# A change to a kernel

A Trainium2 kernel in Tile. Each change is traced through the code before it is run; then its result is given, and at the end why.

## The inputs

From the reference program:

~~~python
D_MODEL = 1024
BATCH = 1
SEQ = 512
DEPTH = 1
MIX_WIDTH = 512
FOX_HEAD_DIM = 64
FOX_HEADS = MIX_WIDTH // FOX_HEAD_DIM
FOX_BLOCK = 128
HGRN_KEY_DIM = 64
HGRN_HEADS = MIX_WIDTH // HGRN_KEY_DIM
HGRN_VAL_DIM = MIX_WIDTH // HGRN_HEADS
HGRN_CHUNK = 64
RWKV_HEAD_DIM = 64
RWKV_HEADS = MIX_WIDTH // RWKV_HEAD_DIM
RWKV_DECAY_RANK = 64
RWKV_ICLR_RANK = 64
RWKV_VRES_RANK = 32
RWKV_GATE_RANK = 128
RWKV_LN_EPS = 64e-5
N_BRANCH = 3
D_FF = 2816
CONV_WIDTH = 3
NORM_EPS = 1e-6
MASK_VALUE = -1e30
LOG_FLOOR = 1e-30
FOX_SIZES = (MIX_WIDTH, MIX_WIDTH, MIX_WIDTH, FOX_HEADS)
HGRN_SIZES = (MIX_WIDTH, MIX_WIDTH, MIX_WIDTH, MIX_WIDTH)
RWKV_SIZES = (MIX_WIDTH, MIX_WIDTH, MIX_WIDTH, RWKV_DECAY_RANK, RWKV_ICLR_RANK, RWKV_GATE_RANK)
GATE_SIZES = (D_MODEL, D_MODEL, D_MODEL)
GROUP_SIZES = (sum(FOX_SIZES), sum(HGRN_SIZES), sum(RWKV_SIZES), sum(GATE_SIZES))
N_IN = sum(GROUP_SIZES)
kernel_name = 'hybrid_fox_hgrn2_rwkv7_block'
_first_inputs = setup_inputs
~~~

The reference program's inputs, by name, type and shape:

~~~text
x: float32 [1, 512, 1024]
c: float32 [1, 1024]
w_ada: float32 [1, 1024, 6144]
b_ada: float32 [1, 6144]
norm1_g: float32 [1, 1024]
norm2_g: float32 [1, 1024]
w_in: float32 [1, 1024, 8456]
fox_b_f: float32 [1, 8]
fox_q_gain: float32 [1, 64]
fox_k_gain: float32 [1, 64]
hgrn_lb: float32 [1, 512]
hgrn_o_gain: float32 [1, 64]
rwkv_mu: float32 [1, 1792]
rwkv_w0: float32 [1, 512]
rwkv_w2: float32 [1, 64, 512]
rwkv_a0: float32 [1, 512]
rwkv_a2: float32 [1, 64, 512]
rwkv_g2: float32 [1, 128, 512]
rwkv_k_k: float32 [1, 512]
rwkv_k_a: float32 [1, 512]
rwkv_r_k: float32 [1, 8, 64]
rwkv_ln_w: float32 [1, 512]
rwkv_ln_b: float32 [1, 512]
rwkv_vres_down: float32 [0, 1024, 32]
rwkv_vres_mu: float32 [0, 32]
rwkv_v0: float32 [0, 512]
rwkv_v2: float32 [0, 32, 512]
w_branch: float32 [1, 3, 512, 1024]
w_out: float32 [1, 1024, 1024]
w_up: float32 [1, 1024, 5632]
conv_w: float32 [1, 3, 5632]
conv_b: float32 [1, 5632]
w_down: float32 [1, 2816, 1024]
~~~

## The kernel

This version passes the check below. Parts that the changes do not touch are left out, as marked.

~~~python
import math
from contextlib import ExitStack
import concourse.bass as bass
import concourse.tile as tile
from concourse import mybir
from concourse._compat import with_exitstack
F32 = mybir.dt.float32
F32R = mybir.dt.float32r
I32 = mybir.dt.int32
AF = mybir.ActivationFunctionType
ALU = mybir.AluOpType
AX = mybir.AxisListType
PSUM = bass.MemoryType.PSUM
DRAM = bass.MemoryType.DRAM
D, S, W, DFF = 1024, 512, 512, 2816
FOX0, HG0, RW0, GA0 = 0, 1544, 3592, 5384
EXPM = math.exp(-0.5)
CONST_COLS = [("ident", 128), ("gmask0", 128), ("gmask1", 128), ("bones", 128),
              ("hind32", 32), ("half16", 2), ("half32", 2), ("id64", 64), ("sel8", 8), ("i16", 256), ("causal", 512)]
CONST_OFF, _o = {}, 0
for _n, _w in CONST_COLS:
    CONST_OFF[_n] = (_o, _o + _w)
    _o += _w
NCONST = _o
LEVELS = (1, 2, 4, 8, 16, 32)
ROWS = [("b_ada", 48), ("norm1_g", 8), ("norm2_g", 8), ("rwkv_mu", 14), ("rwkv_w0", 4), ("rwkv_a0", 4),
        ("rwkv_k_k", 4), ("rwkv_k_a", 4), ("rwkv_r_k", 4), ("rwkv_ln_w", 4), ("rwkv_ln_b", 4),
        ("hgrn_lb", 4), ("fox_q_gain", 1), ("fox_k_gain", 1), ("hgrn_o_gain", 1), ("fox_b_f", 1)]
ROW_OFF, _o = {}, 0
for _n, _w in ROWS:
    ROW_OFF[_n] = _o
    _o += _w
NROWS = _o
NFIRST = 56
@with_exitstack
def block_kernel(ctx: ExitStack, tc: tile.TileContext, I, out, dbg=None, upto=99):
    nc = tc.nc
    sync, v, s, g, pe = nc.sync, nc.vector, nc.scalar, nc.gpsimd, nc.tensor
    P = 128
    cp = ctx.enter_context(tc.tile_pool(name="c", bufs=1))
    hp = ctx.enter_context(tc.tile_pool(name="h", bufs=1))
    wp = ctx.enter_context(tc.tile_pool(name="w", bufs=3))
    bp = ctx.enter_context(tc.tile_pool(name="b", bufs=1))
    dp = ctx.enter_context(tc.tile_pool(name="d", bufs=1, space=DRAM))
    psm = ctx.enter_context(tc.tile_pool(name="psm", bufs=3, space=PSUM))
    psb = ctx.enter_context(tc.tile_pool(name="psb", bufs=5, space=PSUM))
    NP2 = 62
    WB = (3, 6, 6)
    LO_POOL = 3
    ADAB = 4
    ET = mybir.EngineType
    MAN = None
    LAT = (0.5, 2.5)
    MORDER = (1, 0, 2)
    cnt = [0]
    def nm(n):
        cnt[0] += 1
        return f"{n}_{cnt[0]}"
    def T2(n, shape=(P, 512), dt=F32):
        return bp.tile(list(shape), dt, tag="p2", bufs=NP2, name=nm(n))
    def small(n, shape, bufs=2):
        return bp.tile(list(shape), F32, tag="sm_" + n, bufs=bufs, name=nm(n))
    clk = [0.0]
    def mm(o, lhsT, rhs, start=True, stop=True):
        n = rhs.free_size() if hasattr(rhs, "free_size") else math.prod(rhs.shape[1:])
        if rhs.dtype == F32R:
            clk[0] += n / 2400
        else:
            half = (0.5 if lhsT.shape[0] <= 64 else 1.0) * (0.25 if math.prod(lhsT.shape[1:]) <= 32 else 1.0)
            clk[0] += half * max(0.17, n / 600)
        return pe.matmul(o, lhsT=lhsT, rhs=rhs, start=start, stop=stop)
    def transpose(o, i, idn):
        clk[0] += 0.11 if i.shape[0] > 64 else 0.07
        pe.transpose(o, i, idn)
    avail = {}
    def need(*keys):
        for k in keys:
            while k not in avail:
                yield None
        t = max(avail[k][0] for k in keys) - clk[0]
        if t > 0:
            yield t
        return [avail[k][1] for k in keys]
    def post(key, val, lat=0.0):
        avail[key] = (clk[0] + lat, val)
    def run(streams):
        live = [[gen, 0.0, False] for gen in streams]
        while live:
            done = False
            for st in live:
                if st[1] > clk[0] + 1e-9:
                    continue
                c0, n0 = clk[0], len(avail)
                try:
                    lat = next(st[0])
                except StopIteration:
                    live.remove(st)
                    done = True
                    break
                if lat is None and c0 == clk[0] and n0 == len(avail):
                    continue
                lat = lat or 0.0
                st[1] = clk[0] + (lat * LAT[0] + LAT[1] if lat else 0.0)
                done = True
                break
            if not done:
                later = [st[1] for st in live if st[1] > clk[0] + 1e-9]
                assert later, "streams wait for each other"
                clk[0] = min(later)
    def PSM():
        return psm.tile([P, 512], F32, tag="mm", name=nm("mm"))
    def PSB():
        return psb.tile([P, 512], F32, tag="br", name=nm("br"))
    def dump(name, ap_sb, ap_dram):
        if dbg is not None and name in dbg:
            sync.dma_start(ap_dram(dbg[name]), ap_sb)
    def bc(ap, axis, shape):
        return ap.unsqueeze(axis).broadcast_to(list(shape))
    def as3(t, b):
        return t.rearrange("p (a b) -> p a b", b=b)
    ET = mybir.EngineType
    if MAN:
        ctx.enter_context(tc.manual_schedule(engines=MAN))
    con = cp.tile([P, NCONST], F32, name="con")
    lmask = cp.tile([P, 6, 64], I32, name="lmask")
    last = {}
    def behind(key, emit):
        if key in last:
            with tc.issue_after(last[key]):
                r = emit()
        else:
            r = emit()
        last[key] = r.ins
        return r
    def first_dma(o, i):
        behind("dma", lambda: sync.dma_start(o, i))
    crow = cp.tile([8, P], F32, name="crow")
    first_dma(crow, I["c"].rearrange("l (a b) -> (l a) b", b=P))
    first_dma(con[:, 0:P], I["consts"][:, 0:P])
    def K(n):
        a, b = CONST_OFF[n]
        return con[:, a:b]
    ident = K("ident")
    neghalf = cp.tile([P, 64], F32, name="neghalf")
    g.memset(neghalf, -0.5)
    ones = cp.tile([P, P], F32, name="ones")
    g.memset(ones, 1.0)
    cols = cp.tile([P, NROWS], F32, name="cols")
    def C(n, j=0, k=1):
        o = ROW_OFF[n] + j
        return cols[:, o:o + k]
    def load_rows(names, first):
        q = first_dma if first else g.dma_start
        rows = T2("rows", [P, P])
        if not first:
            g.memset(rows, 0.0)
        base = 0 if first else NFIRST
        for n, w in names:
            o = ROW_OFF[n] - base
            src = I[n]
            if n == "fox_b_f":
                q(rows[o:o + 1, 0:8], src)
            elif w == 1:
                for hh in range(2):
                    q(rows[o:o + 1, hh * 64:hh * 64 + 64], src)
            else:
                src = src.rearrange("l (a b) -> (l a) b", b=128) if n != "rwkv_r_k" else src.rearrange(
                    "l (a e) d -> (l a) (e d)", e=2)
                q(rows[o:o + w, :], src)
        return rows
    def put_rows(rows, first):
        a, b = (0, NFIRST) if first else (NFIRST, NROWS)
        ps = PSB()
        pe.transpose(ps[:, 0:b - a], rows[0:b - a, :], ident[0:b - a, 0:b - a])
        v.tensor_copy(cols[:, a:b], ps[:, 0:b - a])
    modc = cp.tile([P, 48], F32, name="modc")
    def ada_load(j, start=False):
        raws = []
        for k in range(8):
            raw = T2("ada") if start else wp.tile([P, 512], F32, tag="ada", bufs=ADAB, name=nm("ada"))
            (first_dma if start else sync.dma_start)(raw, I["w_ada"][0, k * P:(k + 1) * P, j * 512:(j + 1) * 512])
            raws.append(raw)
        return raws
    rows1 = load_rows(ROWS[2:], False)
    ada_raw = {2: ada_load(2, True)}
    rows0 = load_rows(ROWS[:2], True)
    ada_raw[0] = ada_load(0, True)
    xt = [[T2("x") for _ in range(2)] for _ in range(4)]
    for tt in range(4):
        for hf in range(2):
            first_dma(xt[tt][hf], I["x"][0, tt * P:(tt + 1) * P, hf * 512:(hf + 1) * 512])
    ada_raw[3] = ada_load(3, True)
    w_in = I["w_in"][0]
    first_tiles = [RW0 + 12 * P, RW0 + 4 * P, RW0]
    fraw = []
    for c0 in first_tiles:
        raw = wp.tile([P, 4, P], F32, tag="raw", bufs=WB[0], name=nm("raw"))
        first_dma(raw, w_in[0:512, c0:c0 + P].rearrange("(k p) n -> p k n", p=P))
        fraw.append(raw)
    ada_raw[1] = ada_load(1, True)
    for i, c0 in enumerate(first_tiles):
        raw = wp.tile([P, 4, P], F32, tag="raw", bufs=WB[0], name=nm("raw"))
        first_dma(raw, w_in[512:1024, c0:c0 + P].rearrange("(k p) n -> p k n", p=P))
        fraw.append(raw)
    first_dma(con[:, P:], I["consts"][:, P:])
    first_dma(lmask, I["masks"].rearrange("p (a b) -> p a b", b=64))
    ps0 = PSB()
    pe.transpose(ps0[:, 0:8], crow, ident[0:8, 0:8])
    ccol = small("ccol", [P, 8], 1)
    v.tensor_copy(ccol, ps0[:, 0:8])
    cs = small("cs", [P, 8], 1)
    s.activation(cs, ccol, AF.Sigmoid)
    v.tensor_tensor(out=cs, in0=cs, in1=ccol, op=ALU.mult)
    cb = cp.tile([P, 8, 32], F32, name="cb")
    v.tensor_copy(cb, bc(cs, 2, [P, 8, 32]))
    sel = cp.tile([P, 1], F32, name="sel")
    v.tensor_reduce(out=sel, in_=ident.rearrange("p (a b) -> p a b", b=32)[:, :, 0], axis=AX.X, op=ALU.add)
    def ada_put(j, ps):
        v.tensor_tensor(out=modc[:, 4 * j:4 * j + 4], in0=ps[:, 0:4], in1=C("b_ada", 4 * j, 4), op=ALU.add)
    def ada_first(j):
        ps = PSM()
        for k in range(8):
            q = k % 4
            mm(ps[32 * q:32 * q + 32, :], cb[:, k, :], ada_raw[j][k], k < 4, k >= 4)
        part = T2("adap")
        s.activation(part, ps, AF.Copy)
        ps = PSM()
        for q in range(4):
            last["ada"] = mm(ps[:, q:q + 1], part[:, q * P:(q + 1) * P], sel).ins
        ada_put(j, ps)
    def rstd_of(ss, n, eps, dst, w):
        g.tensor_scalar(out=dst, in0=ss, scalar1=1.0 / n, scalar2=eps, op0=ALU.mult, op1=ALU.add)
        g.tensor_tensor(out=dst, in0=dst, in1=neghalf[:, :w], op=ALU.pow)
    hhi = hp.tile([P, 8, 512], F32R, tag="hhi", name="hhi")
    hlo = hp.tile([P, 8, 512], F32R, tag="hlo", name="hlo")
    def normed(xs):
        ss = small("ss", [P, 2], 4)
        for hf in range(2):
            junk = T2("junk")
            last["sq"] = s.activation(junk, xs[hf], AF.Square, accum_out=ss[:, hf:hf + 1]).ins
        v.tensor_tensor(out=ss[:, 0:1], in0=ss[:, 0:1], in1=ss[:, 1:2], op=ALU.add)
        r = small("r", [P, 1], 4)
        rstd_of(ss[:, 0:1], D, 1e-6, r, 1)
        pair = []
        for hf in range(2):
            t = T2("xn")
            last["xn"] = v.tensor_scalar_mul(t, xs[hf], r).ins
            pair.append(t)
        return pair
    def modulation(sc, gname, sc_j, ks):
        v.scalar_tensor_tensor(out=sc[:, ks], in0=modc[:, sc_j + ks.start:sc_j + ks.stop], scalar=1.0,
                               in1=C(gname, ks.start, ks.stop - ks.start), op0=ALU.add, op1=ALU.mult)
    def turned(xn, tts, k):
        ps = PSB()
        for i, tt in enumerate(tts):
            pe.transpose(ps[:, i * P:(i + 1) * P], xn[tt][k // 4][:, (k % 4) * P:(k % 4 + 1) * P], ident)
        return ps
    def modulated(ps, tts, k, sc, sh_j, hi, lo):
        n = len(tts) * P
        tsl = slice(tts[0] * P, tts[0] * P + n)
        hf32 = T2("hf")
        last["mod"] = s.activation(hf32[:, :n], ps[:, :n], AF.Identity, bias=modc[:, sh_j + k:sh_j + k + 1], scale=sc[:, k:k + 1]).ins
        last["hi"] = v.tensor_copy(hi[:, k, tsl], hf32[:, :n]).ins
        v.tensor_tensor(out=lo[:, k, tsl], in0=hf32[:, :n], in1=hi[:, k, tsl].bitcast(F32), op=ALU.subtract)
    nld = [0]
    def split(raw, shape, leng):
        hi = wp.tile(list(shape), F32R, tag="whi", bufs=WB[1], name=nm("whi"))
        lo = wp.tile(list(shape), F32R, tag="wlo", bufs=WB[2], name=nm("wlo"))
        s.activation(hi, raw, AF.Copy)
        (g if leng == "g" else v).tensor_tensor(out=lo, in0=raw, in1=hi.bitcast(F32), op=ALU.subtract)
        return hi, lo
    def load(src, r0, nr, c0, ncol):
        nld[0] += 1
        sh = [P, nr // P, ncol]
        raw = wp.tile(sh, F32, tag="raw", bufs=WB[0], name=nm("raw"))
        sync.dma_start(raw, src[r0:r0 + nr, c0:c0 + ncol].rearrange("(k p) n -> p k n", p=P))
        return split(raw, sh, "g" if nld[0] % LO_POOL == 0 else "v")
    def load4(src, c0, hf):
        hi, lo = load(src, hf * 512, 512, c0, P)
        return [(hi[:, k, :], lo[:, k, :]) for k in range(4)]
    def load8(src, c0):
        return load4(src, c0, 0) + load4(src, c0, 1)
    def mm3(ps, lh, ll, rh, rl, first, last):
        mm(ps, lh, rh, first, False)
        mm(ps, lh, rl, False, False)
        mm(ps, ll, rh, False, last)
    ALLT = list(range(4))
    put_rows(rows0, True)
    ada_first(2)
    ada_first(0)
    xn = [normed(xt[tt]) for tt in range(4)]
    tps = [turned(xn, ALLT, k) for k in range(4)]
    sc1 = small("sc1", [P, 8], 1)
    modulation(sc1, "norm1_g", 8, slice(0, 4))
    for k in range(4):
        modulated(tps[k], ALLT, k, sc1, 0, hhi, hlo)
    fw = []
    for i, raw in enumerate(fraw[:3]):
        with tc.issue_after(last["sq"]), tc.issue_after(last["hi" if i else "xn"]):
            hi, lo = split(raw, [P, 4, P], "v")
        fw.append([(hi[:, k, :], lo[:, k, :]) for k in range(4)])
    fps = []
    ada_first(3)
    tps = [turned(xn, ALLT, k) for k in range(4, 8)]
    ada_first(1)
    modulation(sc1, "norm1_g", 8, slice(4, 8))
    for k in range(4, 8):
        modulated(tps[k - 4], ALLT, k, sc1, 0, hhi, hlo)
    for i in range(3):
        fps.append(PSM())
        for k in range(4):
            mm3(fps[i], fw[i][k][0], fw[i][k][1], hhi[:, k, :], hlo[:, k, :], k == 0, False)
        with tc.issue_after(last["hi"]), tc.issue_after(last["mod"]):
            hi, lo = split(fraw[3 + i], [P, 4, P], "v")
        fw[i] += [(hi[:, k, :], lo[:, k, :]) for k in range(4)]
    with tc.issue_after(last["ada"]):
        put_rows(rows1, False)
    for k in range(8):
        dump("h", hhi[:, k, :].bitcast(F32), lambda d: d[k * P:(k + 1) * P, :])
    HS = [slice(0, 64), slice(64, 128)]
    def chunk_tokens(src, dst):
        ps = PSB()
        for tt in range(4):
            transpose(ps[:, tt * P:(tt + 1) * P], src[:, tt * P:(tt + 1) * P], ident)
        for par in range(2):
            pv = ps[HS[par]].rearrange("p (c e b) -> p c e b", e=2, b=64)
            for hh in range(2):
                for d in dst:
                    s.activation(d(hh, par), pv[:, :, hh, :], AF.Copy)
    def head_rstd(pss, n, eps, dst):
        v.tensor_scalar(out=dst, in0=pss, scalar1=1.0 / n, scalar2=eps, op0=ALU.mult, op1=ALU.add)
        g.tensor_tensor(out=dst, in0=dst, in1=neghalf[:, :dst.shape[-1]], op=ALU.pow)
    def head_spread(rn):
        rnx = T2("rnx")
        v.tensor_copy(as3(rnx, 64), bc(rn, 2, [P, 8, 64]))
        return rnx
    def head_bcast(rnx):
        psr = PSB()
        for tt in range(4):
            transpose(psr[:, tt * P:(tt + 1) * P], rnx[:, tt * P:(tt + 1) * P], ident)
        return psr
    def head_sums(sqs, sums=None):
        n = len(sqs) * P
        ps = PSB()
        for i, sq in enumerate(sqs):
            for q in range(4):
                mm(ps[32 * q:32 * q + 32, i * P:(i + 1) * P], ones[:, 0:32] if sums else K("hind32"), sq[:, q * P:(q + 1) * P])
# ... lines 348 to 350 left out
        ps = PSB()
        for i in range(len(sqs)):
            transpose(ps[:, i * P:(i + 1) * P], t[:, i * P:(i + 1) * P], ident)
        return ps[:, :n].rearrange("p (i q m) -> p i q m", q=4, m=32)
    lbm = small("lbm", [P, 4])
    lbe = small("lbe", [P, 4])
    lbr = small("lbr", [P, 4])
    lb = small("lb", [P, 4])
    omlb = small("omlb", [P, 4])
    v.tensor_tensor(out=lbm, in0=C("hgrn_lb", 0, 4), in1=C("hgrn_lb", 0, 4), op=ALU.subtract)
    s.activation(lbe, lbm, AF.Exp)
    v.reciprocal(lbr, lbe)
    v.tensor_tensor(out=lbr, in0=lbr, in1=lbe, op=ALU.mult)
    v.tensor_tensor(out=lb, in0=lbr, in1=lbr, op=ALU.subtract)
    v.tensor_scalar(out=omlb, in0=lb, scalar1=-1.0, scalar2=1.0, op0=ALU.mult, op1=ALU.add)
    def split_y(y):
        hi, lo = T2("yhi", dt=F32R), T2("ylo", dt=F32R)
        s.activation(hi, y, AF.Copy)
        g.tensor_tensor(out=lo, in0=y, in1=hi.bitcast(F32), op=ALU.subtract)
        return hi, lo
    def hgrn(gi):
        sig, q = yield from need(("hf", gi), ("hq", gi))
        gate = T2("gate")
# ... lines 374 to 410 left out
        V = T2("V", [P, 8, 64])
# ... lines 412 to 416 left out
        ps = PSB()
# ... lines 418 to 420 left out
        mt = T2("M", [P, 8, 64])
# ... lines 422 to 426 left out
        ps = PSB()
# ... lines 428 to 440 left out
        on = T2("on", [P, 8, 64])
# ... lines 442 to 444 left out
        ps = PSB()
# ... lines 446 to 468 left out
    ncum = dp.tile([2, 8, 512], F32, name="ncum")
# ... lines 470 to 475 left out
        ps = PSB()
# ... lines 477 to 484 left out
        ps = PSB()
# ... lines 486 to 492 left out
        s.activation(nz, nz, AF.Ln, bias=1.0)
# ... lines 494 to 503 left out
    def fox_evac(n, gi, ps):
        raw = T2(n)
        s.activation(raw, ps, AF.Copy)
        post((n, gi), raw, 1.0)
    def fox(gi):
# ... lines 509 to 514 left out
        pss = yield from head_sums(sqs)
# ... lines 516 to 518 left out
        QK = []
# ... lines 520 to 537 left out
        ps = PSB()
        for tt in range(4):
            transpose(ps[:, tt * P:(tt + 1) * P], vc[:, tt * P:(tt + 1) * P], ident)
        V = T2("fv")
# ... lines 542 to 544 left out
        for tt in range(4):
            n = (tt + 1) * P
            PTs, Ls = [], []
            for hh in range(2):
                QT, KT = QK[hh], QK[2 + hh]
                ps = PSB()
                mm(ps[:, :n], QT[:, tt * P:(tt + 1) * P], KT[:, :n])
                L = T2("L")
# ... lines 553 to 570 left out
            for hh in range(2):
# ... lines 572 to 574 left out
                PT = T2("PT")
# ... lines 576 to 593 left out
        raw, hi, lo = T2("w2", [64, 512]), T2("w2h", dt=F32R), T2("w2l", [64, 512], F32R)
# ... lines 595 to 601 left out
    ones64 = cp.tile([P, 64], F32, name="ones64")
# ... lines 603 to 609 left out
        s.activation(t, ps, AF.Identity, scale=omu[:, j:j + 1], bias=0.0)
# ... lines 611 to 632 left out
    def f2(ap):
        return ap.rearrange("p a b -> p (a b)")
    def dview(t, off, dims):
        flat = t if len(t.shape) == 1 else t.rearrange("a b -> (a b)")
        base = flat[0:1]
        return bass.AP(base.tensor, base.offset + off, dims)
    def rwkv_a(gi):
# ... lines 640 to 643 left out
        def lowrank(ps, i):
            mm(ps, w2s[i][0][:, gs], L1[i], True, False)
            mm(ps, w2s[i][1][:, gs], L1[i][0:64, :], False, True)
# ... lines 647 to 649 left out
        s.activation(a, psa, AF.Sigmoid, bias=C("rwkv_a0", gi))
# ... lines 651 to 653 left out
        s.activation(sg, psw, AF.Sigmoid, bias=C("rwkv_w0", gi))
        sq = T2("ksq")
        s.activation(sq, kx, AF.Square, scale=C("rwkv_k_k", gi))
        yield 1.5
        rn = small("rn", [P, 8])
        pss = yield from head_sums([sq])
# ... lines 660 to 673 left out
        s.activation(wx, sg, AF.Exp, scale=-EXPM)
        wi = T2("wi")
        s.activation(wi, cum, AF.Exp, scale=EXPM)
        s.activation(cum, cum, AF.Exp, scale=-EXPM)
# ... lines 678 to 685 left out
        AR, BK = [], []
        for hf in range(2):
# ... lines 688 to 701 left out
        G, BT = [[None, None], [None, None]], []
        Ld = T2("Ld", [P, 8, 64])
        for hf in range(2):
# ... lines 705 to 713 left out
        d1 = dp.tile([8 * 8320], F32, tag="d1", bufs=2, name=nm("d1"))
        for hh in range(2):
            sync.dma_start(dview(d1, hh * 4160, [[64, 64], [8320, 8], [1, 64]]), Ld[HS[hh]])
        lt = T2("lt", [64, 2, 16, 16])
        lam, tmp = lt[:, 0], lt[:, 1]
        sync.dma_start(lam, dview(d1, 0, [[1040, 64], [64, 16], [1, 16]]))
        XZ = T2("XZ", [64, 2, 16, 16])
        X = XZ[:, 0, :, :]
# ... lines 722 to 728 left out
        for hh in range(2):
# ... lines 730 to 733 left out
            bt = T2("BT", [P, 8, 64])
            s.activation(bt, as3(ps, 64), AF.Copy)
            BT.append(bt)
            yield 0.0
        yield 4.0
        for st in range(15):
            n, w = 15 - st, st + 1
            v.tensor_tensor(out=tmp[:, 0:n, 0:w], in0=bc(lam[:, st, st + 1:], 2, [64, n, w]),
                            in1=bc(X[:, st, 0:w], 1, [64, n, w]), op=ALU.mult)
            v.tensor_tensor(out=X[:, st + 1:, 0:w], in0=X[:, st + 1:, 0:w], in1=tmp[:, 0:n, 0:w], op=ALU.subtract)
            yield 0.5
        g.tensor_copy(XZ[:, 1, :, :], X.rearrange("p i j -> p j i"))
        d2 = dp.tile([2, 8 * 2048], F32, tag="d2", bufs=2, name=nm("d2"))
        Xc = T2("Xc", [P, 2, 8, 16])
        for x in range(2):
            sync.dma_start(d2[x].rearrange("(s e) -> s e", e=256), XZ[:, x].rearrange("p i j -> p (i j)"))
            sync.dma_start(Xc[:, x], dview(d2, x * 8 * 2048, [[16, 128], [2048, 8], [1, 16]]))
        UV = [T2("UV", [P, 4, 2, 64]) for _ in range(2)]
        MV = [T2("MV", [P, 4, 2, 64]) for _ in range(2)]
        yield 1.0
        chunk_tokens(vx, [lambda hh, par: UV[par][HS[1 - hh], :, hh, :], lambda hh, par: MV[par][HS[1 - hh], :, hh, :]])
        yield 5.0
        Q = [slice(32 * q, 32 * q + 32) for q in range(4)]
# ... lines 757 to 761 left out
        ps = PSB()
# ... lines 763 to 765 left out
        Y16 = T2("Y16", [P, 8, 32])
        s.activation(Y16, ps[:, 0:256].rearrange("p (c j) -> p c j", j=32), AF.Copy)
        yield 0.6
        ps = PSB()
# ... lines 770 to 774 left out
        XZ32 = T2("XZ32", [P, 2, 8, 32])
        v.tensor_tensor(out=XZ32, in0=XZ16, in1=ps.rearrange("p (x c j) -> p x c j", x=2, j=32), op=ALU.subtract)
        yield 0.8
        Z64 = T2("Z64", [P, 8, 64])
        v.tensor_tensor(out=Z64.rearrange("p c (b j) -> p c b j", b=2), in0=bc(XZ32[:, 1], 2, [P, 8, 2, 32]),
                        in1=K("half32").unsqueeze(1).unsqueeze(3).broadcast_to([P, 8, 2, 32]), op=ALU.mult)
        ps = PSB()
# ... lines 782 to 785 left out
        for hh in range(2):
            s.activation(Y32[Q[2 * hh + 1]], ps[Q[2 * hh + 1], 0:256].rearrange("p (c j) -> p c j", j=32), AF.Copy)
        yield 0.8
        ps = PSB()
# ... lines 790 to 792 left out
        for hh in range(2):
            v.tensor_scalar(out=Z64[Q[2 * hh], :, 32:64], in0=ps[Q[2 * hh], 0:256].rearrange("p (c j) -> p c j", j=32),
                            scalar1=-1.0, scalar2=0.0, op0=ALU.mult, op1=ALU.add)
            for hf in range(2):
                s.activation(G[hh][hf][HS[hh], :, 0:64], AR[hf][HS[hh], :, 0, :], AF.Copy)
        post(("A", gi), (G, BT, AR, UV, MV, Z64, wc, bv), 1.2)
        yield 0.0
    def rwkv_b(gi):
        gs = slice(gi * P, (gi + 1) * P)
        (G, BT, AR, UV, MV, Z64, wc, bv), = yield from need(("A", gi))
        ot = T2("ot", [P, 8, 64])
        xst = T2("xst", [P, 4, 2, 64])
        for c in range(8):
            hf, cl = c // 4, c % 4
            uv, mv = UV[c % 2][:, c // 2], MV[c % 2][:, c // 2]
            ps = PSB()
            for hh in range(2):
                ho = HS[1 - hh]
                if c > 0:
                    mm(ps[HS[hh], 0:64], G[hh][hf][:, cl, 0:64], mv[:, hh, :])
                else:
                    mm(ps[HS[hh], 0:64], G[hh][hf][ho, cl, 0:64], uv[ho, hh, :])
            xs = xst[:, cl, 0, :]
            v.tensor_copy(xs, ps[:, 0:64])
            if 0 < c < 7:
                for hh in range(2):
# ... lines 819 to 821 left out
            for hh in range(2):
                mm(ps[HS[hh], 64:128], Z64[HS[hh], c, :], xs[HS[hh], :])
            for hh in range(2):
                v.tensor_scalar(out=uv[HS[hh], hh, :], in0=ps[HS[hh], 64:128], scalar1=-1.0, scalar2=0.0,
# ... lines 826 to 839 left out
            for hh in range(2):
                hs = HS[hh]
                o = ps[hs, 192:256]
                if c > 0:
                    mm(o, AR[hf][hs, cl, 1, :], mv[hs, hh, :], True, False)
                mm(o, G[hh][hf][:, cl, 64:128], uv[:, hh, :], c == 0, True)
            s.activation(ot[:, c, :], ps[:, 192:256], AF.Copy)
            yield 0.3
        post(("chained", gi), None)
        sm = small("gsum", [P, 8])
        v.tensor_reduce(out=sm, in_=ot, axis=AX.X, op=ALU.add, negate=True)
        v.tensor_scalar(out=sm, in0=sm, scalar1=1.0 / 64, scalar2=0.0, op0=ALU.mult, op1=ALU.add)
# ... lines 852 to 856 left out
        yield 0.7
        vr = small("gvar", [P, 8])
        v.tensor_reduce(out=vr, in_=sq, axis=AX.X, op=ALU.add)
        head_rstd(vr, 64, 64e-5, vr)
# ... lines 861 to 864 left out
        ps = PSB()
# ... lines 866 to 870 left out
        y = T2("yr")
        s.activation(y, ps, AF.Identity, scale=C("rwkv_ln_w", gi), bias=C("rwkv_ln_b", gi))
        yield 0.7
        v.tensor_tensor(out=y, in0=y, in1=bv, op=ALU.add)
        v.tensor_tensor(out=y, in0=y, in1=psg, op=ALU.mult)
        yield 1.2
        dump("yr", y, lambda d: d[gi * P:(gi + 1) * P, :])
        post(("y", 2, gi), y, 0.0)
    gt1 = [T2("gt1") for _ in range(2)]
    gt2 = [T2("gt2") for _ in range(2)]
    mg = []
    def proj(c0, evac, *arg, after=None):
        def compute(w):
            ps = PSM()
            for k in range(8):
                mm3(ps, w[k][0], w[k][1], hhi[:, k, :], hlo[:, k, :], k == 0, k == 7)
                yield 0.0
            evac(*arg, ps)
        return lambda: load8(w_in, c0), compute, after
    def gate_evac(key, ps):
        t = T2("gt")
        s.activation(t, ps, AF.Sigmoid)
        post(key, t)
    def ysplit(i):
        def compute(_):
            for k in range(4):
                y, = yield from need(("y", i, k))
                hi, lo = T2("yhi", dt=F32R), T2("ylo", dt=F32R)
                s.activation(hi, y, AF.Copy)
                (g if k % 2 else v).tensor_tensor(out=lo, in0=y, in1=hi.bitcast(F32), op=ALU.subtract)
                post(("ys", i, k), (hi, lo))
        return lambda: None, compute, [("y", i, k) for k in range(4)]
    def merge(i, mt, first):
        def compute(w):
            whi, wlo = w
            y = []
            for k in range(4):
                y += yield from need(("ys", i, k))
            ps = PSM()
            for k in range(4):
                mm3(ps, whi[:, k, :], wlo[:, k, :], y[k][0], y[k][1], k == 0, k == 3)
                yield 0.0
            gt, = yield from need(("gate", i, mt))
            if first:
                mg.append(T2("mg"))
                v.tensor_tensor(out=mg[mt], in0=ps, in1=gt, op=ALU.mult)
            else:
                v.tensor_tensor(out=gt, in0=ps, in1=gt, op=ALU.mult)
                g.tensor_tensor(out=mg[mt], in0=mg[mt], in1=gt, op=ALU.add)
        return lambda: load(I["w_branch"][0, i], 0, 512, mt * P, P), compute, [("y", i, k) for k in range(4)] + [("gate", i, mt)]
    def ada_stream():
        yield 60.0
        for j in (6, 7, 8, 9, 4, 5, 10, 11):
            raws = ada_load(j)
            acc = T2("adac")
            yield 3.0
            for k in range(8):
                if k == 0:
                    v.tensor_scalar(out=acc, in0=raws[k], scalar1=cs[:, 0:1], scalar2=0.0, op0=ALU.mult, op1=ALU.add)
                else:
                    v.scalar_tensor_tensor(out=acc, in0=raws[k], scalar=cs[:, k:k + 1], in1=acc, op0=ALU.mult, op1=ALU.add)
                yield 3.0
            if 6 <= j < 10:
                pss = yield from head_sums([acc], "ones32")
                v.tensor_tensor(out=modc[:, 4 * j:4 * j + 4], in0=pss[:, 0, :, 0], in1=C("b_ada", 4 * j, 4), op=ALU.add)
            else:
                bb = T2("bb")
                sync.dma_start(bb, I["b_ada"][0:1, j * 512:(j + 1) * 512].partition_broadcast(P)[:, 0, :])
                ps = PSB()
                mm(ps, ones, acc)
                dst = (gt1 if j < 6 else gt2)[j % 2]
                v.tensor_tensor(out=dst, in0=ps, in1=bb, op=ALU.add)
            yield 3.0
    def big(jobs):
        def pick():
            for i, job in enumerate(jobs):
                if all(k in avail for k in job[2]):
                    del jobs[i]
                    return job, job[0]()
            return None
        nxt = None
        while jobs or nxt:
            if nxt is None:
                nxt = pick()
            if nxt is None:
                yield None
                continue
            cur, nxt = nxt, pick()
            yield from cur[0][1](cur[1])
            yield 0.0
    def proj_rest(i, n, j):
        def compute(_):
            for k in range(4):
                w = fw[i][4 + k]
                mm3(fps[i], w[0], w[1], hhi[:, 4 + k, :], hlo[:, 4 + k, :], False, k == 3)
                yield 0.0
            rwkv_evac(n, j, fps[i])
        return lambda: None, compute, []
    jobs = [proj_rest(0, "rwa", 12), proj_rest(1, "rk", 4), proj_rest(2, "rr", 0)]
    for gi in range(4):
        def gate(n):
            return [(n, gi - 1)] if gi else []
        for n, j in (("rk", 4 + gi), ("rr", gi), ("rv", 8 + gi))[0 if gi else 2:]:
            jobs.append(proj(RW0 + j * P, rwkv_evac, n, j, after=gate("rwkv_a")))
        for n, o in (("hf", 512), ("hq", 0), ("hi", 1024), ("hg", 1536)):
            jobs.append(proj(HG0 + o + gi * P, hgrn_evac, n, gi, after=gate("hgrn")))
        if gi == 0:
            jobs.append(proj(RW0 + 13 * P, rwkv_evac, "rg", 13, after=[]))
        for n, o in (("fq", 0), ("fk", 512), ("fv", 1024)):
            jobs.append(proj(FOX0 + o + gi * P, fox_evac, n, gi, after=gate("fox")))
    first, late = True, [("fox", 3)]
    for i in MORDER:
        jobs.append(ysplit(i))
        jobs += [proj(GA0 + i * D + mt * P, gate_evac, ("gate", i, mt), after=late) for mt in range(8)]
        late = late + [("y", i, k) for k in range(4)]
        jobs += [merge(i, mt, first) for mt in range(8)]
        first = False
    def each(f):
        for gi in range(4):
            post((f.__name__, gi), None)
            yield from f(gi)
    def foxes():
        yield from fox_decay()
        yield from each(fox)
    run([each(rwkv_b), each(rwkv_a), each(hgrn), foxes(), ada_stream(), big(jobs)])
    for k in range(8):
        dump("mg", mg[k], lambda d: d[k * P:(k + 1) * P, :])
    mhi = hp.tile([P, 8, 512], F32R, tag="hhi", name="mhi")
    mlo = hp.tile([P, 8, 512], F32R, tag="hlo", name="mlo")
    for k in range(8):
        s.activation(mhi[:, k, :], mg[k], AF.Copy)
        v.tensor_tensor(out=mlo[:, k, :], in0=mg[k], in1=mhi[:, k, :].bitcast(F32), op=ALU.subtract)
    wo = []
    for k in range(8):
        for q in range(2):
            raw = wp.tile([P, 512], F32, tag="raw", bufs=WB[0], name=nm("wo"))
            sync.dma_start(raw, I["w_out"][0, k * P:(k + 1) * P, q * 512:(q + 1) * 512])
            hi, lo = T2("wohi", dt=F32R), T2("wolo", dt=F32R)
            s.activation(hi, raw, AF.Copy)
            (g if q else v).tensor_tensor(out=lo, in0=raw, in1=hi.bitcast(F32), op=ALU.subtract)
            wo.append((hi, lo))
    x1 = [[T2("x1") for _ in range(2)] for _ in range(4)]
    for tt in range(4):
        for hf in range(2):
            sync.dma_start(x1[tt][hf], I["x"][0, tt * P:(tt + 1) * P, hf * 512:(hf + 1) * 512])
    for tt in range(4):
        tsl = slice(tt * P, (tt + 1) * P)
        for q in range(2):
            ps = PSM()
            for k in range(8):
                mm3(ps, mhi[:, k, tsl], mlo[:, k, tsl], wo[2 * k + q][0], wo[2 * k + q][1], k == 0, k == 7)
            t = T2("t1")
            v.tensor_tensor(out=t, in0=ps, in1=gt1[q], op=ALU.mult)
            xs = x1[tt][q]
            g.tensor_tensor(out=xs, in0=xs, in1=t, op=ALU.add)
    for tt in range(4):
        for q in range(2):
            dump("x1", x1[tt][q], lambda d: d[tt * P:(tt + 1) * P, q * 512:(q + 1) * 512])
    h2hi = hp.tile([P, 8, 512], F32R, tag="hhi", name="h2hi")
    h2lo = hp.tile([P, 8, 512], F32R, tag="hlo", name="h2lo")
    xn = [normed(x1[tt]) for tt in range(4)]
    sc2 = small("sc2", [P, 8], 1)
    modulation(sc2, "norm2_g", 32, slice(0, 8))
    for k in range(8):
        modulated(turned(xn, ALLT, k), ALLT, k, sc2, 24, h2hi, h2lo)
    cw_rows = T2("cw_rows", [44, 4, 128])
    s.dma_start(cw_rows[:, 0:3, :], I["conv_w"][0].rearrange("w (j p) -> j w p", p=P))
    s.dma_start(cw_rows[:, 3, :], I["conv_b"][0].rearrange("(j p) -> j p", p=P))
    cw = cp.tile([P, 4, 44], F32, name="cw")
    ps = PSB()
    for i in range(4):
        pe.transpose(ps[:, i * 44:(i + 1) * 44], cw_rows[:, i, :], ident[0:44, 0:44])
    v.tensor_copy(cw, as3(ps[:, 0:176], 44))
    w_up = I["w_up"][0]
    ACT = []
    for j in range(22):
        us = []
        for part in range(2):
            jj = part * 22 + j
            w = load8(w_up, jj * P)
            ps = PSM()
            for k in range(8):
                mm3(ps, w[k][0], w[k][1], h2hi[:, k, :], h2lo[:, k, :], k == 0, k == 7)
            u = T2("u")
            s.activation(u, ps, AF.Identity, scale=cw[:, 2, jj:jj + 1], bias=cw[:, 3, jj:jj + 1])
            v.scalar_tensor_tensor(out=u[:, 1:], in0=ps[:, :511], scalar=cw[:, 1, jj:jj + 1], in1=u[:, 1:], op0=ALU.mult, op1=ALU.add)
            v.scalar_tensor_tensor(out=u[:, 2:], in0=ps[:, :510], scalar=cw[:, 0, jj:jj + 1], in1=u[:, 2:], op0=ALU.mult, op1=ALU.add)
            us.append(u)
        sg = T2("sg")
        s.activation(sg, us[1], AF.Sigmoid)
        v.tensor_tensor(out=us[1], in0=us[1], in1=sg, op=ALU.mult)
        v.tensor_tensor(out=us[0], in0=us[0], in1=us[1], op=ALU.mult)
        ahi, alo = T2("ahi", dt=F32R), T2("alo", dt=F32R)
        s.activation(ahi, us[0], AF.Copy)
        v.tensor_tensor(out=alo, in0=us[0], in1=ahi.bitcast(F32), op=ALU.subtract)
        ACT.append((ahi, alo))
    acc = [PSM() for _ in range(3)] + [PSB() for _ in range(5)]
    w_down = I["w_down"][0]
    for k in range(22):
        for q in range(2):
            whi, wlo = load(w_down, k * P, P, q * 512, 512)
            for tt in range(4):
                tsl = slice(tt * P, (tt + 1) * P)
                mm3(acc[tt * 2 + q], ACT[k][0][:, tsl], ACT[k][1][:, tsl], whi[:, 0, :], wlo[:, 0, :], k == 0, k == 21)
    for tt in range(4):
        for q in range(2):
            t = T2("t2")
            v.tensor_tensor(out=t, in0=acc[tt * 2 + q], in1=gt2[q], op=ALU.mult)
            xs = x1[tt][q]
            v.tensor_tensor(out=t, in0=xs, in1=t, op=ALU.add)
            sync.dma_start(out[0, tt * P:(tt + 1) * P, q * 512:(q + 1) * 512], t)
def _constants(np):
    i = np.arange(128)
    c = {}
    c["ident"] = np.eye(128)
    sp, tp = i[:, None] % 64, i[None, :] % 64
    rho = i[None, :] >= 64
    m = np.where(rho, sp <= tp, sp < tp).astype(np.float64)
    off = (i[:, None] % 64) // 16 != (i[None, :] % 64) // 16
    for hh in range(2):
        own = (i[:, None] // 64 == hh) & (i[None, :] < 64)
        c[f"gmask{hh}"] = np.where(own & ~off, 0.0, m)
    c["half16"] = (i[:, None] % 32) // 16 == np.arange(2)[None, :]
    c["half32"] = (i[:, None] % 64) // 32 == np.arange(2)[None, :]
    c["bones"] = (i[:, None] // 64) == (i[None, :] // 64)
    c["hind32"] = (i[:, None] // 64) == np.arange(32)[None, :]
    c["id64"] = (i[:, None] % 64) == np.arange(64)[None, :]
    c["sel8"] = (i[:, None] % 32) == np.arange(8)[None, :]
    c["i16"] = np.broadcast_to(np.eye(16).reshape(1, 256), (128, 256))
    c["causal"] = np.concatenate([np.zeros((128, 384)), np.where(i[None, :] > i[:, None], -1e30, 0.0)], axis=1)
    con = np.concatenate([np.asarray(c[n], np.float32).reshape(128, w) for n, w in CONST_COLS], axis=1)
    masks = []
    s_, t_ = i[:, None] % 64, np.arange(64)[None, :]
    for mm in LEVELS:
        masks.append((s_ // (2 * mm) == t_ // (2 * mm)) & (t_ % (2 * mm) >= mm) & (s_ % (2 * mm) < mm))
    return np.ascontiguousarray(con), np.ascontiguousarray(np.concatenate(masks, axis=1).astype(np.int32))
_INS = ['x', 'c', 'w_ada', 'b_ada', 'norm1_g', 'norm2_g', 'w_in', 'fox_b_f', 'fox_q_gain', 'fox_k_gain',
        'hgrn_lb', 'hgrn_o_gain', 'rwkv_mu', 'rwkv_w0', 'rwkv_w2', 'rwkv_a0', 'rwkv_a2', 'rwkv_g2',
        'rwkv_k_k', 'rwkv_k_a', 'rwkv_r_k', 'rwkv_ln_w', 'rwkv_ln_b', 'w_branch', 'w_out', 'w_up',
        'conv_w', 'conv_b', 'w_down']
def kernel(**inputs):
    import numpy as _np
# ... lines 1113 to 1120 left out
    for name, a in feeds.items():
        arrays[f"in_{name}_dram"] = a
        aps[name] = nc.dram_tensor(f"in_{name}_dram", a.shape, _mybir.dt.from_np(a.dtype), kind="ExternalInput").ap()
    out = nc.dram_tensor("out_0_dram", (1, S, D), F32, kind="ExternalOutput").ap()
# ... lines 1125 to 1129 left out
~~~

## The check

Each version is built for the chip and then run in the instruction-level simulator with its race detector on. The run must end, and the outputs must be finite and agree with the reference within bounds. A version can fail by a data race, a semaphore race, a deadlock, NaN or inf, wrong values, a read of memory that it has not written, or a refusal by the build. The simulator fills memory that was never written with NaN and refuses most reads of bytes that still belong to an earlier tile. Tile gives a tile its slot at its first write; tiles of one tag take their slots in the order in which the code first writes them, while other ready work may be reordered; a deadlock over slots is found when the kernel is built.

## Change 1, to the kernel above

~~~diff
--- before.py
+++ after.py
@@ -900,7 +900,19 @@
                 (g if k % 2 else v).tensor_tensor(out=lo, in0=y, in1=hi.bitcast(F32), op=ALU.subtract)
                 post(("ys", i, k), (hi, lo))
         return lambda: None, compute, [("y", i, k) for k in range(4)]
-    def merge(i, mt, first):
+    mhl, wo = [], []
+    def wo_job(k):
+        def compute(_):
+            for q in range(2):
+                raw = wp.tile([P, 512], F32, tag="raw", bufs=WB[0], name=nm("wo"))
+                sync.dma_start(raw, I["w_out"][0, k * P:(k + 1) * P, q * 512:(q + 1) * 512])
+                hi, lo = T2("wohi", dt=F32R), T2("wolo", dt=F32R)
+                s.activation(hi, raw, AF.Copy)
+                (g if q else v).tensor_tensor(out=lo, in0=raw, in1=hi.bitcast(F32), op=ALU.subtract)
+                wo.append((hi, lo))
+            yield 0.0
+        return lambda: None, compute, [("gate", MORDER[2], 7)]
+    def merge(i, mt, first, final):
         def compute(w):
             whi, wlo = w
             y = []
@@ -916,7 +928,13 @@
                 v.tensor_tensor(out=mg[mt], in0=ps, in1=gt, op=ALU.mult)
             else:
                 v.tensor_tensor(out=gt, in0=ps, in1=gt, op=ALU.mult)
-                g.tensor_tensor(out=mg[mt], in0=mg[mt], in1=gt, op=ALU.add)
+                (v if final else g).tensor_tensor(out=mg[mt], in0=mg[mt], in1=gt, op=ALU.add)
+            if final:
+                if mt == 0:
+                    for n in ("hhi", "hlo"):
+                        mhl.append(hp.tile([P, 8, 512], F32R, tag=n, name="m" + n))
+                s.activation(mhl[0][:, mt, :], mg[mt], AF.Copy)
+                v.tensor_tensor(out=mhl[1][:, mt, :], in0=mg[mt], in1=mhl[0][:, mt, :].bitcast(F32), op=ALU.subtract)
         return lambda: load(I["w_branch"][0, i], 0, 512, mt * P, P), compute, [("y", i, k) for k in range(4)] + [("gate", i, mt)]
     def ada_stream():
         yield 60.0
@@ -983,7 +1001,10 @@
         jobs.append(ysplit(i))
         jobs += [proj(GA0 + i * D + mt * P, gate_evac, ("gate", i, mt), after=late) for mt in range(8)]
         late = late + [("y", i, k) for k in range(4)]
-        jobs += [merge(i, mt, first) for mt in range(8)]
+        for mt in range(8):
+            if i == MORDER[2]:
+                jobs.append(wo_job(mt))
+            jobs.append(merge(i, mt, first, i == MORDER[2]))
         first = False
     def each(f):
         for gi in range(4):
@@ -995,44 +1016,55 @@
     run([each(rwkv_b), each(rwkv_a), each(hgrn), foxes(), ada_stream(), big(jobs)])
     for k in range(8):
         dump("mg", mg[k], lambda d: d[k * P:(k + 1) * P, :])
-    mhi = hp.tile([P, 8, 512], F32R, tag="hhi", name="mhi")
-    mlo = hp.tile([P, 8, 512], F32R, tag="hlo", name="mlo")
-    for k in range(8):
-        s.activation(mhi[:, k, :], mg[k], AF.Copy)
-        v.tensor_tensor(out=mlo[:, k, :], in0=mg[k], in1=mhi[:, k, :].bitcast(F32), op=ALU.subtract)
-    wo = []
-    for k in range(8):
-        for q in range(2):
-            raw = wp.tile([P, 512], F32, tag="raw", bufs=WB[0], name=nm("wo"))
-            sync.dma_start(raw, I["w_out"][0, k * P:(k + 1) * P, q * 512:(q + 1) * 512])
-            hi, lo = T2("wohi", dt=F32R), T2("wolo", dt=F32R)
-            s.activation(hi, raw, AF.Copy)
-            (g if q else v).tensor_tensor(out=lo, in0=raw, in1=hi.bitcast(F32), op=ALU.subtract)
-            wo.append((hi, lo))
+    mhi, mlo = mhl
     x1 = [[T2("x1") for _ in range(2)] for _ in range(4)]
     for tt in range(4):
         for hf in range(2):
             sync.dma_start(x1[tt][hf], I["x"][0, tt * P:(tt + 1) * P, hf * 512:(hf + 1) * 512])
-    for tt in range(4):
+    h2 = []
+    sc2 = small("sc2", [P, 8], 1)
+    modulation(sc2, "norm2_g", 32, slice(0, 8))
+    xn = [None] * 4
+    def out_mm(ps, tt, q, k):
         tsl = slice(tt * P, (tt + 1) * P)
-        for q in range(2):
-            ps = PSM()
-            for k in range(8):
-                mm3(ps, mhi[:, k, tsl], mlo[:, k, tsl], wo[2 * k + q][0], wo[2 * k + q][1], k == 0, k == 7)
-            t = T2("t1")
-            v.tensor_tensor(out=t, in0=ps, in1=gt1[q], op=ALU.mult)
-            xs = x1[tt][q]
-            g.tensor_tensor(out=xs, in0=xs, in1=t, op=ALU.add)
+        mm3(ps, mhi[:, k, tsl], mlo[:, k, tsl], wo[2 * k + q][0], wo[2 * k + q][1], k == 0, k == 7)
+    def out_evac(ps, tt, q):
+        t = T2("t1")
+        v.tensor_tensor(out=t, in0=ps, in1=gt1[q], op=ALU.mult)
+        xs = x1[tt][q]
+        (v if tt == 3 else g).tensor_tensor(out=xs, in0=xs, in1=t, op=ALU.add)
+        if q == 1:
+            xn[tt] = normed(x1[tt])
+    def norm_half(i):
+        tts = [2 * i, 2 * i + 1]
+        if not h2:
+            for n in ("2hi", "2lo"):
+                h2.append([T2("h" + n, dt=F32R) for _ in range(8)])
+        for k in range(8):
+            ps = turned(xn, tts, k)
+            hf32 = T2("hf")
+            tsl = slice(i * 256, i * 256 + 256)
+            s.activation(hf32[:, 0:256], ps[:, 0:256], AF.Identity, bias=modc[:, 24 + k:25 + k], scale=sc2[:, k:k + 1])
+            v.tensor_copy(h2[0][k][:, tsl], hf32[:, 0:256])
+            (g if k % 2 else v).tensor_tensor(out=h2[1][k][:, tsl], in0=hf32[:, 0:256], in1=h2[0][k][:, tsl].bitcast(F32),
+                                              op=ALU.subtract)
+    tiles = [(tt, q) for tt in range(4) for q in range(2)]
+    pss = [PSM() for _ in range(3)]
+    for k in range(8):
+        for ps, (tt, q) in zip(pss, tiles):
+            out_mm(ps, tt, q, k)
+    for ps, (tt, q) in zip(pss, tiles):
+        out_evac(ps, tt, q)
+    for i, (tt, q) in enumerate(tiles[3:]):
+        ps = PSM()
+        for k in range(8):
+            out_mm(ps, tt, q, k)
+        out_evac(ps, tt, q)
+        if (tt, q) == (2, 1):
+            norm_half(0)
     for tt in range(4):
         for q in range(2):
             dump("x1", x1[tt][q], lambda d: d[tt * P:(tt + 1) * P, q * 512:(q + 1) * 512])
-    h2hi = hp.tile([P, 8, 512], F32R, tag="hhi", name="h2hi")
-    h2lo = hp.tile([P, 8, 512], F32R, tag="hlo", name="h2lo")
-    xn = [normed(x1[tt]) for tt in range(4)]
-    sc2 = small("sc2", [P, 8], 1)
-    modulation(sc2, "norm2_g", 32, slice(0, 8))
-    for k in range(8):
-        modulated(turned(xn, ALLT, k), ALLT, k, sc2, 24, h2hi, h2lo)
     cw_rows = T2("cw_rows", [44, 4, 128])
     s.dma_start(cw_rows[:, 0:3, :], I["conv_w"][0].rearrange("w (j p) -> j w p", p=P))
     s.dma_start(cw_rows[:, 3, :], I["conv_b"][0].rearrange("(j p) -> j p", p=P))
@@ -1042,15 +1074,27 @@
         pe.transpose(ps[:, i * 44:(i + 1) * 44], cw_rows[:, i, :], ident[0:44, 0:44])
     v.tensor_copy(cw, as3(ps[:, 0:176], 44))
     w_up = I["w_up"][0]
+    def up_mm(w, ps, tsl):
+        for k in range(8):
+            mm3(ps[:, tsl], w[k][0], w[k][1], h2[0][k][:, tsl], h2[1][k][:, tsl], k == 0, k == 7)
+    begun = []
+    for jj in (0, 22, 1):
+        begun.append((load8(w_up, jj * P), PSM()))
+        up_mm(*begun[-1], slice(0, 256))
+    norm_half(1)
+    for b in begun:
+        up_mm(*b, slice(256, 512))
     ACT = []
     for j in range(22):
         us = []
         for part in range(2):
             jj = part * 22 + j
-            w = load8(w_up, jj * P)
-            ps = PSM()
-            for k in range(8):
-                mm3(ps, w[k][0], w[k][1], h2hi[:, k, :], h2lo[:, k, :], k == 0, k == 7)
+            if begun:
+                ps = begun.pop(0)[1]
+            else:
+                w = load8(w_up, jj * P)
+                ps = PSM()
+                up_mm(w, ps, slice(0, 512))
             u = T2("u")
             s.activation(u, ps, AF.Identity, scale=cw[:, 2, jj:jj + 1], bias=cw[:, 3, jj:jj + 1])
             v.scalar_tensor_tensor(out=u[:, 1:], in0=ps[:, :511], scalar=cw[:, 1, jj:jj + 1], in1=u[:, 1:], op0=ALU.mult, op1=ALU.add)
@@ -1066,18 +1110,23 @@
         ACT.append((ahi, alo))
     acc = [PSM() for _ in range(3)] + [PSB() for _ in range(5)]
     w_down = I["w_down"][0]
-    for k in range(22):
+    KT = 19
+    def down_mm(k, q, tt, w):
+        tsl = slice(tt * P, (tt + 1) * P)
+        mm3(acc[tt * 2 + q], ACT[k][0][:, tsl], ACT[k][1][:, tsl], w[0][:, 0, :], w[1][:, 0, :], k == 0, k == 21)
+    for k in range(KT):
         for q in range(2):
-            whi, wlo = load(w_down, k * P, P, q * 512, 512)
+            w = load(w_down, k * P, P, q * 512, 512)
             for tt in range(4):
-                tsl = slice(tt * P, (tt + 1) * P)
-                mm3(acc[tt * 2 + q], ACT[k][0][:, tsl], ACT[k][1][:, tsl], whi[:, 0, :], wlo[:, 0, :], k == 0, k == 21)
-    for tt in range(4):
-        for q in range(2):
+                down_mm(k, q, tt, w)
+    ws = [[load(w_down, k * P, P, q * 512, 512) for k in range(KT, 22)] for q in range(2)]
+    for q in range(2):
+        for tt in range(4):
+            for k in range(KT, 22):
+                down_mm(k, q, tt, ws[q][k - KT])
             t = T2("t2")
             v.tensor_tensor(out=t, in0=acc[tt * 2 + q], in1=gt2[q], op=ALU.mult)
-            xs = x1[tt][q]
-            v.tensor_tensor(out=t, in0=xs, in1=t, op=ALU.add)
+            v.tensor_tensor(out=t, in0=x1[tt][q], in1=t, op=ALU.add)
             sync.dma_start(out[0, tt * P:(tt + 1) * P, q * 512:(q + 1) * 512], t)
 def _constants(np):
     i = np.arange(128)
~~~

### Trace

1. The diff, in order.
   - `wo_job(k)`: moves the `w_out` loads and splits into `big(jobs)`; `wp` tag `raw`, four `T2` tiles (tag `p2`) per job.
   - `merge(..., final)`: the last branch adds on `v`, then splits `mg[mt]` into `mhl`, from `hp` tags `hhi`/`hlo`, bufs=1.
   - Job list: a `wo_job` stands before each final merge.
   - Output projection: `out_mm`, `out_evac`, three PSM banks interleaved over k; `xn[tt]` is made after each `q == 1`.
   - `norm_half(i)`: h2 becomes 16 `T2` tiles in tag `p2`, no longer `hp` tags `hhi`/`hlo`.
   - Up projection: `begun` holds three `load8` weight sets and three PSM banks, in column halves 0:256 and 256:512.
   - Down projection: `KT = 19`; the last three k are grouped per (q, tt).
   - `NP2 = 62`, `WB = (3, 6, 6)` and the psm/psb counts do not change.

2. Are all readers of the old `hhi` emitted before `mhl` is made? `merge(2, 0)` needs `("gate", 2, 0)` and every `("y", 2, k)`. All eight branch-2 gates share one `after` and precede the merges in `jobs`, and `pick` takes the first ready job. Their `late` list holds y of branches 1 and 0, so those branches' projections are done; `("y", 2, 3)` covers the rwkv ones. `merge(2, 0)` may be prefetched while gate 7 is current, but its `compute` starts after that. Every `hhi` reader precedes `mhl` in code order, so the slot wait is an ordinary release.

3. Who writes `mg[mt]` before the new reads? Branch 1 appends in mt order, branch 0 adds on g, branch 2 adds on v, then s and v read. The same tile is tracked throughout, so these orders exist.

4. Slots during `wo_job`. If y of branch 2 is ready, the jobs alternate. Live are mg 8, gates 8, ys 8, gt1/gt2 4, which is 28; each job adds 4 and each final merge frees about 2, giving roughly 46 at job 7. If y of branch 2 is late, all eight jobs go first and 32 tiles stand beside rwkv_b's tiles. That is tighter, and parts of rwkv_b are left out, so it stays open and carries no verdict.

5. Output projection. `pss` uses 3 PSM slots, and tiles (1,1) to (3,1) reuse them after each `out_evac`. Each bank has one group, k 0 to 7. `wo[2*k+q]` follows the append order k, then q. For `tt == 3` the add is on v, a legal SBUF operation.

6. Slots at `norm_half(0)`, emitted after (2,1). Live in `p2`: wo 32, x1 8, gt1/gt2 4, xn 6 = 50. Each k adds 2 h2 tiles and passes through one hf. After k=3 the first halves of xn[0] and xn[1] go: 50+8-2 = 56. After k=5: 60. At k=6: hf 61, hi 62, lo would be 63. Does this lock? The (3,0) matmuls read only `mhl` and `wo`, and write a PSM tile whose predecessor's evacuation was coded earlier. They need no later `p2` tile and may be scheduled ahead; their end frees the 16 wo tiles of q=0. This overflow drains.

7. Column halves in one bank. `up_mm(*b, slice(256, 512))` starts with k == 0 in a bank that already holds columns 0:256. The Trainium skill's PSUM page says such a start clears the bank's written bits and leaves data alone. The first-half group had already ended at k == 7, so its sums stay intact.

8. Weights for `begun`. Three `load8` calls make 6 whi and 6 wlo, exactly `WB[1]` and `WB[2]`; raw rotates through 3. Their last readers are the second-half matmuls, which need only `norm_half(1)`. That takes PSB banks and `p2` slots, and wo is gone by then. Fits.

9. Slots during the up loop. Which `p2` tiles live across it?
   - h2: `h2[0][k]` and `h2[1][k]` for k 0..7 are read by every `up_mm`, up to j=21. 16 tiles.
   - x1: 8 tiles, read by `in0=x1[tt][q]` at the very end.
   - gt2: 2 tiles, read at the very end.
   - ACT: `T2("ahi")`, `T2("alo")` per j, kept for the down projection; 44 after j=21.

   The sum is 70 against 62. Before the change h2 sat in `hp`, so 8+2+44 = 54 plus a few temporaries fitted.

10. By hand: the base is 16+8+2 = 26. At j=0: u, u, sg make 29; later ahi and alo replace temporaries, leaving 28. At j=10: 26+20 = 46, peak 49. At j=16: 26+32 = 58, peak 61, leaving 60. At j=17: u for part 0 is 61, u for part 1 is 62, and `sg` needs a 63rd. us[1] cannot be finished without sg, nor us[0] without us[1].

11. Can other ready work free a slot, as in step 6? Test each group.
    - h2: release needs the up matmuls of j=21. Those need PSM tiles; psm has 3. The tiles of j=18 and the first of j=19 can fill the three banks, but their evacuations write `T2("u")`, behind `sg` in tag order. So j=21 is unreachable.
    - ACT[0]: its release needs `down_mm(0, q, tt)` for all tt. acc[0..2] are PSM tiles behind all 44 up banks in tag `mm`, so those matmuls cannot start. The PSB accumulators alone do not finish ACT[0]'s readers.
    - x1 and gt2: their last readers follow the whole down projection.

    No release is reachable, hence a cycle: `sg` waits for a slot, the slot for j=21's or the down matmuls, these for PSM banks, the banks for `u`, and `u` for its turn behind `sg`.

12. Down tail: the loads for `ws` hold 3 tiles per q, 6 in all, matching 6 whi and 6 wlo. For each bank, k 19, 20, 21 follow 0..18 with stop at 21. Correct in itself.

13. Weighing. The slot cycle in the up loop follows from fixed counts and holds in every schedule; the wo timing of step 4 is only possible and is of the same kind. Values, PSUM groups and `mhl` reuse close. The forecast is a deadlock over `p2` slots, found when the kernel is built.

Verdict before the run: it deadlocks (chance of passing: 4 in 100).

### Result

The version deadlocked.

~~~text
DeadlockException: Deadlock detected!
Tile sg_2118_10139 (needed by I-10140, InstActivation from kernel.py::1104) is waiting for a slot of tag 'p2' of pool 'b' (bufs=62); all of that tag's slots are held by ahi_1803_8650, ahi_1815_8703, ahi_1834_8793, ahi_1853_8883, ahi_1872_8973, ahi_1891_9063, ahi_1910_9153, ahi_1929_9243, ahi_1948_9333, ahi_1967_9423, ahi_1986_9513, ahi_2005_9603, ahi_2024_9693, ahi_2043_9783, ahi_2062_9873, ahi_2081_9963, ahi_2100_10053, alo_1804_8651, alo_1816_8704, alo_1835_8794, alo_1854_8884, alo_1873_8974, alo_1892_9064, alo_1911_9154, alo_1930_9244, alo_1949_9334, alo_1968_9424, alo_1987_9514, alo_2006_9 [cut]
Tile mm_2154_10290 (needed by I-10291, InstMatmult from kernel.py::71) is waiting for a slot of tag 'mm' of pool 'psm' (bufs=3); all of that tag's slots are held by mm_2127_10159, mm_2135_10200, mm_2146_10249.
Tile whi_2179_10419 (needed by I-10421, InstActivation from kernel.py::269) is waiting for a slot of tag 'whi' of pool 'w' (bufs=6); all of that tag's slots are held by whi_2149_10280, whi_2152_10286, whi_2160_10329, whi_2163_10335, whi_2168_10370, whi_2171_10376.
Tile raw_2189_10464 (needed by I-10465, InstDMACopy from kernel.py::276) is waiting for a slot of tag 'raw' of pool 'w' (bufs=3); all of that tag's slots are held by raw_2178_10417, raw_2181_10423, raw_2186_10458.
If the tiles on a line above must be live at the same time, raise bufs= for their tag or give some of them another tag.
  line 1174, in kernel: with _tile.TileContext(nc) as tc:
~~~

## Trying a fix

Steps 9 to 11 found this: `sg_2118` of tag `p2` is the 63rd tile at j=17, its holder list cut after part of `alo`; the `mm` line's 3 banks wait behind it. Sixteen ACT tiles fit the idle `hhi`/`hlo` storage, so h2 keeps its early writes.

~~~diff
--- before.py
+++ after.py
@@ -1086,4 +1086,5 @@
         up_mm(*b, slice(256, 512))
     ACT = []
+    act8 = [hp.tile([P, 8, 512], F32R, tag=n, name="a" + n) for n in ("hhi", "hlo")]
     for j in range(22):
         us = []
@@ -1105,5 +1106,8 @@
         v.tensor_tensor(out=us[1], in0=us[1], in1=sg, op=ALU.mult)
         v.tensor_tensor(out=us[0], in0=us[0], in1=us[1], op=ALU.mult)
-        ahi, alo = T2("ahi", dt=F32R), T2("alo", dt=F32R)
+        if j < 8:
+            ahi, alo = act8[0][:, j, :], act8[1][:, j, :]
+        else:
+            ahi, alo = T2("ahi", dt=F32R), T2("alo", dt=F32R)
         s.activation(ahi, us[0], AF.Copy)
         v.tensor_tensor(out=alo, in0=us[0], in1=ahi.bitcast(F32), op=ALU.subtract)
~~~

At j=21 tag `p2` holds h2 16, x1 8, gt2 2 and 26 earlier ACT tiles, 52 in all; u, u, sg, ahi and alo bring 57 of 62. The `hhi`/`hlo` slots wait only for output matmuls coded earlier, and no space is added. The remaining risk is a second fault in the column halves or the down tail, which the build had not yet proved; both look sound. Chance of passing: 88 in 100.

The patched version passed the check.

The pass confirms that the moved ACT tiles end the slot cycle, and that no second fault stood behind it for the check; the patched version was not run on a chip. The patch cures the fault for the check and keeps every part of the change, the early h2 writes included. h2 itself could have gone back to `hhi`/`hlo`, untested here, but its first writes would then wait for the last output matmuls that read `mhl`.

## Why change 1 failed

The deciding rule is that a tile takes its slot at its first write, and tiles of one tag are first written in code order. It comes from the description of Tile given with the check. Before the change h2 lay in `hp`, outside tag `p2`. The tag therefore had to hold only `x1`, `gt2`, the ACT pairs and a few temporaries in the up loop, and those fitted.

On a chip. The build stops while the instructions are being ordered, so no program exists and nothing reaches a chip.

The trace in hindsight. The forecast of a deadlock was right, and steps 9 to 11 decided it.

One aside in step 11 is false: "their last readers follow the whole down projection". In the changed tail each `x1[tt][q]` is read after its own bank's `k = 21`, with other banks' matmuls still to come; only the last follows all. Likewise the last reader of `gt2[0]` is coded before the last matmuls of the `q = 1` banks. The cycle is unaffected, since every bank needs `k = 21`.

Step 4 was left open, partly because of left-out `rwkv_b` lines. The patched version keeps the `wo_job` arrangement and `NP2 = 62` and passes, so those slots suffice there. It also keeps h2 in `p2` during `norm_half(0)`, which bears out step 6: that overflow drains.

To carry over. When a change moves a buffer into a shared rotating tag, add it to everything that tag keeps alive in each later loop, not just where it is made. Then check whether any holder's last reader can run before the waiting tile, counting the PSUM banks that reader needs.
